# A change to a kernel

A Trainium2 kernel in Tile. Each change is traced through the code before it is run; then its result is given, and at the end why.

## The inputs

From the reference program:

~~~python
D_MODEL = 1024
BATCH = 1
SEQ = 1024
DEPTH = 1
RET_HEADS = 4
RET_DK = 256
RET_DV = 512
RET_CHUNK = 128
RET_QK_W = RET_HEADS * RET_DK
RET_V_W = RET_HEADS * RET_DV
ATT_GROUPS = ((128, 1), (512, 4), (2048, 16))
N_ATT_GROUPS = len(ATT_GROUPS)
ATT_HEADS_PER_GROUP = 4
ATT_HEAD_DIM = 128
ATT_GROUP_W = ATT_HEADS_PER_GROUP * ATT_HEAD_DIM
N_ATT_HEADS = N_ATT_GROUPS * ATT_HEADS_PER_GROUP
REL_BUCKETS = 32
REL_MAX_DIST = 2048
D_FF = 4 * D_MODEL
N_BRANCHES = 2
RMS_EPS = 1e-6
GN_EPS = 1e-5
ROPE_BASE = 10000.0
IN_SIZES = ([RET_QK_W, RET_QK_W, RET_V_W, RET_V_W]
            + [ATT_GROUP_W] * (3 * N_ATT_GROUPS)
            + [D_MODEL] * N_BRANCHES)
IN_COLS = sum(IN_SIZES)
IN_OFFSETS = [sum(IN_SIZES[:i + 1]) for i in range(len(IN_SIZES) - 1)]
kernel_name = "hybrid_retention_dilated_attn_block"
_drawn_inputs = setup_inputs
def setup_inputs(seed: int = 0) -> dict:
    key = jax.random.key(seed)
    ks = jax.random.split(key, 18)
    nrm = jax.random.normal
    f32 = jnp.float32
    return {
        "x": nrm(ks[0], (BATCH, SEQ, D_MODEL), f32),
        "c": nrm(ks[1], (BATCH, D_MODEL), f32),
        "w_ada": nrm(ks[2], (DEPTH, D_MODEL, 6 * D_MODEL), f32) * D_MODEL ** -0.5,
        "b_ada": nrm(ks[3], (DEPTH, 6 * D_MODEL), f32) * 0.02,
        "norm1_g": 1.0 + 0.02 * nrm(ks[4], (DEPTH, D_MODEL), f32),
        "w_in": nrm(ks[5], (DEPTH, D_MODEL, IN_COLS), f32) * D_MODEL ** -0.5,
        "rel_bias": nrm(ks[6], (REL_BUCKETS, N_ATT_HEADS), f32) * 0.5,
        "ret_gn_g": 1.0 + 0.02 * nrm(ks[7], (DEPTH, RET_V_W), f32),
        "ret_gn_b": 0.02 * nrm(ks[8], (DEPTH, RET_V_W), f32),
        "w_ret_out": nrm(ks[9], (DEPTH, RET_V_W, D_MODEL), f32) * RET_V_W ** -0.5,
        "w_att_out": nrm(ks[10], (DEPTH, ATT_GROUP_W, D_MODEL), f32) * ATT_GROUP_W ** -0.5,
        "w_o": nrm(ks[11], (DEPTH, D_MODEL, D_MODEL), f32) * D_MODEL ** -0.5,
        "norm2_g": 1.0 + 0.02 * nrm(ks[12], (DEPTH, D_MODEL), f32),
        "w_ff1": nrm(ks[13], (DEPTH, D_MODEL, D_FF), f32) * D_MODEL ** -0.5,
        "w_ff2": nrm(ks[14], (DEPTH, D_FF, D_MODEL), f32) * D_FF ** -0.5,
        "norm_f_g": 1.0 + 0.02 * nrm(ks[15], (D_MODEL,), f32),
    }
def setup_inputs(seed=0):
    import zlib
    import numpy as np
    out = dict(_drawn_inputs(seed))
    spreads = {}
    factors = {'norm1_g': 5.291,
     'ret_gn_g': 21.418,
     'ret_gn_b': 21.525,
     'norm2_g': 13.749,
     'norm_f_g': 21.063,
     'rel_bias': 14.762}
    for name, (base, spread) in spreads.items():
        noise = np.random.default_rng([zlib.crc32(name.encode()), seed]).standard_normal(out[name].shape)
        drawn = base * np.exp(spread * noise) if base else spread * noise
        out[name] = __import__('jax').numpy.asarray(drawn.astype(out[name].dtype))
    for name, factor in factors.items():
        out[name] = (out[name] * factor).astype(out[name].dtype)
    return out
~~~

## The kernel

This version passes the check below. Parts that the changes do not touch are left out, as marked.

~~~python
import itertools
import math
from contextlib import ExitStack
import numpy as np
import concourse.bass as bass
import concourse.tile as tile
from concourse import mybir
from concourse._compat import with_exitstack
F32 = mybir.dt.float32
F32R = mybir.dt.float32r
AF = mybir.ActivationFunctionType
ALU = mybir.AluOpType
# ... lines 13 to 111 left out
def block_kernel(ctx, tc, io, stop=None, dbg=None):
# ... lines 113 to 168 left out
    ORDER = ("11", "s1", "s3", "s2", "12", "22", "s4")
# ... lines 170 to 234 left out
        def run(self, items, sums, before=lambda q, n: None, after=lambda q, n: None, ahead=lambda q, n: False,
                rate=lambda q: 9, between=lambda q, n: None):
# ... lines 237 to 757 left out
    def u_place(i, part, j):
        name = f"uw{part}{i}{j}"
        return whl.tile([P, 1024], F32R, tag="w" + part, name=name) if i % 2 == 0 else x4(name, F32R)
    def u_block(i, blk, j):
        s, b = USEQ[i][0], ("11", "12", "21", "22").index(blk)
# ... lines 763 to 852 left out
    def more_values(ahead):
# ... lines 854 to 871 left out
        def pair_load(q):
            for part in (1, 2):
                a_load(q, part)
# ... lines 875 to 893 left out
        for i in range(len(USEQ)):
# ... lines 895 to 911 left out
            for p in range(4):
# ... lines 913 to 922 left out
                if i == last:
                    BA.prep((0, ORDER[p]))
# ... lines 925 to 955 left out
                t = x4(f"xa{name}{m}", F32R)
                XA[name, m] = t[:, :512], t[:, 512:]
            hi, lo = XA[name, m]
            nc.scalar.copy(hi, r)
            late_low(lambda lo=lo, r=r, hi=hi: nc.vector.tensor_sub(lo, r, fv(hi)))
    r_pairs = [("r", t, h) for h in range(H) for t in "qk"]
    a_pairs = [("a", g, p) for p in range(2) for g in range(3)]
    g_pairs = [("g", i) for i in range(len(GATES) // 2)]
    k_pairs = [("k", 2, p) for p in range(2)]
    s_pairs = [("s", i) for i in range(H * 3 // 4)]
    PAIRS = [{"r": r_pairs, "a": a_pairs, "g": g_pairs, "k": k_pairs, "s": s_pairs}[i].pop(0)
             for i in "rargrarkrargrarkgagasss"]
    MOD0 = 16 * len(ORDER) + 4
    NA = len(PAIRS)
    OA = {}
    def a_load(q, part):
        pair = PAIRS[q]
        src = io[{"g": "w_gate2", "a": "w_aq", "k": "w_ak2", "s": "w_rg2"}.get(pair[0]) or f"w_r{pair[1]}"]
        i = 2 * pair[1] + pair[2] if pair[0] == "a" else pair[-1]
        if q == 0 or q % 2 == 0 and part == 2:
            r = x4(f"wa{q}{part}")
        else:
            r = wraw.tile([P, 1024], F32, tag="raw", name=f"wa{q}{part}")
        nc.sync.dma_start(r, src[2 * i + part - 1])
        BA.raw[q, part] = r
    def a_place(kind, name):
        return x4(name, F32R) if kind == "x" else whl.tile([P, 1024], F32R, tag=kind, name=name)
    def a_two(name):
        t = x4(name)
        return t.rearrange("p (a b) -> p a b", a=2)
    pairs = {}
    def a_temps(name, i):
        if i == 0:
            pairs[name] = a_two(name)
        return pairs[name][:, i]
    def a_out(q, n, x, y=None):
        pair = PAIRS[q]
        if q not in OA:
            OA[q] = [x4(f"qa{q}{i}") for i in range(2)]
        i, t = int(n[0]) - 1, int(n[1]) - 1
        o, view = OA[q][i][:, 512 * t:512 * t + 512], lambda z: z
        if pair[0] in "ak" and pair[1] == 1:
            o = OA[q][i].rearrange("p (r n i) -> p r n i", r=4, n=2)[:, :, t, :]
            view = lambda z: z.rearrange("p (i r) -> p r i", r=4)
        elif pair[0] in "ak" and pair[1] == 2:
            o = OA[q][i].rearrange("p (r i) -> p r i", r=8)[:, :, 64 * t:64 * t + 64]
            view = lambda z: z.rearrange("p (i r) -> p r i", r=8)
        f = {"g": AF.Sigmoid, "s": AF.Silu}.get(pair[0], AF.Copy)
        if y is None:
            nc.scalar.activation(o, view(x), f)
        else:
            (nc.vector.tensor_add if n == "12" else nc.vector.tensor_sub)(o, view(x), view(y))
            if pair[0] in "gs":
                nc.scalar.activation(o, o, f)
        if n in ("12", "21"):
            if pair[0] == "g":
                dst = gate_d[GATES[2 * pair[1] + i]]
            elif pair[0] == "a":
                dst = aq_d[pair[2], pair[1], i]
            elif pair[0] == "k":
                dst = ak_d[pair[2], i]
            elif pair[0] == "s":
                dst = srg_d[2 * pair[1] + i]
            else:
                return
            nc.sync.dma_start(dst, OA[q][i])
    def rotate(q):
        _, t, h = PAIRS[q]
        u, v = BA.t[q]
        for hf in range(2):
            hs = slice(512 * hf, 512 * hf + 512)
            x1, x2, cos, sin = OA[q][0][:, hs], OA[q][1][:, hs], cs[:, 0, hs], cs[:, 1, hs]
            for f, o, x, y in ((nc.vector.tensor_mul, u, x2, sin), (nc.vector.tensor_mul, v, x1, sin),
                               (nc.vector.tensor_mul, x1, x1, cos), (nc.vector.tensor_mul, x2, x2, cos),
                               (nc.vector.tensor_sub, x1, x1, u), (nc.vector.tensor_add, x2, x2, v)):
                f(o, x, y)
                yield
        for i in range(2):
            nc.sync.dma_start(qk_d[h][:, 2 * (t == "k") + i], OA[q][i])
    gate_d = [dram.tile([P, S], F32, name=f"gated{i}") for i in range(16)]
# ... lines 1036 to 1043 stand in the diff
            t = cs[:, i % 2]
            if i > 1:
                m = G1 + i - 2
                nc.vector.scalar_tensor_tensor(t, t, 1.0, cb, op0=ALU.mult, op1=ALU.mult, accum_out=mods[:, m:m + 1])
            if i < NV:
                nc.sync.dma_start(t, io["w_ada"][G1 + i])
            if i == NV + 1:
                m = mods[:, G1:G1 + NV]
                nc.vector.tensor_add(m, m, vec[:, VC_BADA + G1:VC_BADA + G1 + NV])
    def queries_keys(ahead):
        for _ in range(4):
            copy_block()
        sums = [(q, n) for q in range(NA) for n in ORDER][4:]
        def before(q, n):
            if n == ORDER[0] and q + 2 < NA:
                for part in (1, 2):
                    a_load(q + 2, part)
        turns = []
        def after(q, n):
            if q == 0 and n == "22":
                gn_signs()
            if q == 3 and n == "22":
                nc.sync.dma_start(decay, io["decay"])
            if n in ("s1", "s2", "12"):
                copy_block()
            if turns:
                next(turns[0], None) or None
            if n == ORDER[-1] and PAIRS[q][0] == "r":
# ... lines 1072 to 1078 stand in the diff
            if q == NA - 1 and n == "12":
                v_base_load(0)
            if q == NA - 1 and n in ("12", "22"):
                v_w(0, int(n == "22"))
                v_low(0, int(n == "22"))
        BA.run([(q, n) for q in range(NA) for n in ORDER], sums, before, after, lambda q, n: n == "s2", lambda q: 1 if q == 0 else 2)
        while turns:
            drain(turns.pop())
        values(ahead)
    VPLAN = {"11": ("11", 1, "a"), "12": ("21", 1, "b"), "s1": ("t1", 1, "c"), "s2": ("t2", -1, "a"),
             "s3": ("t3", -1, "a"), "22": ("t4", -1, "a"), "s4": ("22", 1, "c")}
    VSEQ = [(hp, n) for hp in range(2) for n in VPLAN if n not in ("11", "12")]
    V = {"post": []}
    def v_place(i, part, j):
        name = f"vw{part}{i}{j}"
        return whl.tile([P, 1024], F32R, tag="w" + part, name=name) if i % 3 == 1 else x4(name, F32R)
    def v_load(i):
        hp, n = VSEQ[i]
        for j in range(2):
            lo = V["w", i, j] = v_place(i, "l", j)
            nc.sync.dma_start(fv(lo), wv_d[n][2 * hp + j])
    def v_w(i, j):
        lo, hi, sign = V["w", i, j], v_place(i, "h", j), float(VPLAN[VSEQ[i][1]][1])
        nc.scalar.activation(hi, fv(lo), AF.Copy, scale=sign)
        V["w", i, j] = hi, lo
        V["low", i, j] = lo, hi, sign
    def v_low(i, j):
        lo, hi, sign = V.pop(("low", i, j))
        if sign > 0:
            nc.vector.tensor_sub(lo, fv(lo), fv(hi))
        else:
            nc.vector.scalar_tensor_tensor(lo, fv(lo), -1.0, fv(hi), op0=ALU.mult, op1=ALU.subtract)
    def v_mm(i, p):
        hp, n = VSEQ[i]
        x, _, bank = VPLAN[n]
        new = n == "s1"
        if new:
            V["ps", bank, p] = ps_s(f"v{bank}{hp}{p}")
        for m in range(4):
            xh, xl = (t[:, p * P:p * P + P] for t in XA[x, m])
            wh, wl = (t[:, 512 * (m % 2):512 * (m % 2) + 512] for t in V["w", i, m // 2])
            mm3([V["ps", bank, p]], (xh, xl), [(wh, wl)], new and m == 0, m == 3, True)
    def v_post(i, p):
        hp, n = VSEQ[i]
        ps = V["ps", VPLAN[n][2], p]
        if n == "s1":
            V["r", p] = x4(f"vr{hp}{p}", F32R)
        r1, r2 = (fv(V["r", p])[:, 512 * j:512 * j + 512] for j in range(2))
        if n == "s2":
            nc.scalar.copy(r1, ps)
            return
        if n == "s1":
            nc.scalar.mul(r2, ps, -1.0)
            return
        t = V["r", p].rearrange("p (a b) -> p a b", a=2)
        if n != "s4" and i > len(VSEQ) - 4:
            t = x4(f"vo{i}{p}", F32R).rearrange("p (a b) -> p a b", a=2)
        elif n != "s4":
            t = wraw.tile([P, 2, DV], F32R, tag="raw", name=f"vo{i}{p}")
        if n == "22":
            nc.scalar.mul(t[:, 0], ps, -1.0)
            nc.vector.scalar_tensor_tensor(t[:, 1], ps, -1.0, fv(t[:, 0]), op0=ALU.mult, op1=ALU.subtract)
        else:
            src, dst = {"s3": (r2, r2), "s4": (r1, r2)}[n]
            (nc.vector.tensor_sub if n == "s3" else nc.vector.tensor_add)(dst, src, ps)
            nc.scalar.copy(t[:, 0], dst)
            nc.vector.tensor_sub(t[:, 1], dst, fv(t[:, 0]))
        blk = {"s4": "12", "s3": "22", "22": "21"}[n]
        nc.sync.dma_start(v_d[2 * hp + int(blk[0]) - 1][:, p + 4 * (int(blk[1]) - 1)], fv(t))
    def v_base(hp, p):
        V["ps", "a", p] = ps_s(f"va{hp}{p}")
        nc.scalar.copy(V["ps", "a", p], V["m", hp, p // 2][:, 512 * (p % 2):512 * (p % 2) + 512])
    def v_base_load(hp):
        for j in range(2):
            V["m", hp, j] = t = x4(f"vm{hp}{j}")
            nc.sync.dma_start(t.rearrange("p (a b) -> p a b", a=2), m11_d[hp][:, 2 * j:2 * j + 2])
    def values(ahead):
        last = len(VSEQ) - 1
        for i, (hp, n) in enumerate(VSEQ):
            if i + 2 <= last:
                v_load(i + 2)
            for p in range(4):
                v_mm(i, p)
                if V["post"]:
                    v_post(*V["post"].pop())
                V["post"].append((i, p))
                if i == 3 and p == 0:
                    v_base_load(1)
                if n == "s1" and p > 0:
                    v_base(hp, p - 1)
                if n == "s2" and p == 0:
                    v_base(hp, 3)
                if p < 2 and i < last:
                    v_w(i + 1, p)
                    if p:
                        v_low(i + 1, 0)
# ... lines 1175 to 1181 stand in the diff
                    first["release"]()
                if i == last - 1 and p in (1, 2):
                    jit_qk(p - 1)
                if i == last - 1 and p == 3:
                    ahead(2)
                if i == last and p == 0:
                    for m in range(4):
                        nc.gpsimd.dma_start(hh[2 * m][:, 512:], h12_d[m][:, 0])
                        nc.gpsimd.dma_start(hl[2 * m][:, 512:], h12_d[m][:, 1])
        v_post(*V["post"].pop())
        open_ret()
        chunk_tiles()
        for g in (1, 2):
            fetch(g)
        for i in range(2):
            R["s", i] = [R["p"].tile([P, 2, DV], F32R, name=f"state{n}{i}") for n in "hl"]
        R["state"] = R["p"].tile([P, 2, DV], F32, name="state")
        banks(False, True)
        hd["sT0"] = ps_s("sT00")
    steps.add(first_values, manual=True)
    steps.add(more_values, manual=True)
    steps.add(queries_keys, manual=True)
    RGW, n = [], 0
    for g in range(NG):
        RGW += [g - (g > 1)] * (n < 8 * len(RGW) + 1 <= n + RG[g // NC][g % NC])
        n += RG[g // NC][g % NC]
    for h in range(H):
        for c in range(NC):
            steps.add((lambda h, c: lambda ahead, *w: chunk(h, c, ahead, *w))(h, c),
                      ([wsplit(io["w_rg"][RGW.index(NC * h + c)])] if NC * h + c in RGW else []),
                      manual=True)
    A = {}
    att_ctx = ExitStack()
    right_ctx = ExitStack()
    def open_att():
        ret_ctx.close()
        r0.close()
        A["r1"] = right_ctx.enter_context(tc.tile_pool(name="right1", bufs=1, side="right", reuse_waits="tile"))
        A["p"] = att_ctx.enter_context(tc.tile_pool(name="att", bufs=1, reuse_waits="tile"))
    def ring(name, dt=F32R):
        return A["p"].tile([P, 1024], dt, tag="ring", bufs=8, name=name)
    GW = (1920, 1536, 1024)
    def pslice(g, t, blk):
        if g == 0:
            return (t[:, 0:128], 1) if blk == 0 else (t[:, 128 + 256 * (blk - 1):128 + 256 * blk], 2)
        if g == 1:
            r, n = blk // 2, blk % 2
            return (t[:, 384 * r:384 * r + 128], 1) if n == 0 else (t[:, 384 * r + 128:384 * r + 384], 2)
        return t[:, 128 * blk:128 * (blk + 1)], 1
    def tok(g, blk):
        return slice(128 * blk, 128 * blk + 128)
    def keys(g, blk):
        if g == 0 and blk > 0 or g == 1 and blk % 2 == 1:
            return slice(128 * (blk - 1), 128 * (blk + 1))
        return tok(g, blk)
    def by_blocks(ps, g):
        v = flat(ps)
        if g == 1:
            return v.rearrange("p (n i r) -> p r n i", n=2, r=4)
        if g == 2:
            return v.rearrange("p (i r) -> p r i", r=8)
        return v
    def shaped(t, g):
        if g == 1:
            return t.rearrange("p (r n i) -> p r n i", r=4, n=2)
        if g == 2:
            return t.rearrange("p (r i) -> p r i", r=8)
        return t
    SB = {
        0: [[1, 2], [3, 4], [5, 6], [7, 0]],
        1: [[1, 3], [5, 7], [0, 2, 4, 6]],
        2: [[0, 1, 2, 3], [4, 5, 6, 7]],
    }
    def bias_load(pair):
        bt = A["p"].tile([P, 1280], F32, tag="bias", name=f"bias{pair}")
        A["bias"] = bt
        for g in range(3):
            for a in range(2):
                src = bias_d[g][2 * pair + a]
                if g < 2:
# ... lines 1262 to 1716 left out
    def r_x_load(i):
        n, c = RSEQ[i]
        b = RPLAN[n][0]
        for m in range(4):
            h = 2 * c + m // 2
            src = y_d[h][:, YB.index(b)] if b in YB else yt_d[b][h]
# ... lines 1723 to 1751 left out
    def r_place(i, part, s):
        name = f"rw{part}{i}{s}"
        if i == 0:
            return G["p"].tile([P, 1024], F32R, tag="g0", bufs=8, name=name)
        if i % 3 == 1:
            return whl.tile([P, 1024], F32R, tag="w" + part, name=name)
# ... lines 1758 to 1935 left out
    def w1_load(q, part):
        if q < 2:
            t = G["p"].tile([P, 1024], F32, tag="g1", bufs=8, name=f"w1r{q}{part}")
        elif q < 3:
            t = wraw.tile([P, 1024], F32, tag="raw", name=f"w1r{q}{part}")
        else:
            t = G["p"].tile([P, 1024], F32, tag="g0", bufs=8, name=f"w1r{q}{part}")
        nc.sync.dma_start(t, io["w_ff1"][2 * q + part - 1])
        BF.raw[q, part] = t
# ... lines 1945 to 1974 left out
    def a_sums(q, part):
        e, o = M["out", q]
        r = A["r1"].tile([P, 2, 512], F32, tag="att", bufs=8, name=f"as{q}{part}")
        if part == 0:
# ... lines 1979 to 1985 left out
        nc.sync.dma_start(xs_d[q // 4][:, 3 + 2 * part:5 + 2 * part, q % 4], r)
# ... lines 1987 to 2001 left out
    def ff1(ahead):
# ... lines 2003 to 2079 left out
        for q in (3, 4):
            for part in (1, 2):
                w1_load(q, part)
# ... lines 2083 to 2087 left out
        sums = [(q, n) for q in range(2, NQ) for n in ORDER if (q, n) not in ((2, "11"), (2, "12"))]
# ... lines 2089 to 2091 left out
        def before(q, n):
            if q > 2 and n == ORDER[0] and q + 2 < NQ:
                for part in (1, 2):
                    w1_load(q + 2, part)
# ... lines 2096 to 2099 left out
        late.update({(q + 1, n): (q, part) for q in range(3, 4 * NS) for part, n in enumerate(("11", "s1"))})
# ... lines 2101 to 2131 left out
    def b_raw(c, b, s):
# ... lines 2133 to 2135 left out
        nc.sync.dma_start(t, io["w_ff2s"][(4 * c + ("11", "12", "21", "22").index(b)) * 2 + s])
# ... lines 2137 to 2460 left out
~~~

## The check

Each version is built for the chip and then run in the instruction-level simulator with its race detector on. The run must end, and the outputs must be finite and agree with the reference within bounds. A version can fail by a data race, a semaphore race, a deadlock, NaN or inf, wrong values, a read of memory that it has not written, or a refusal by the build. The simulator fills memory that was never written with NaN and refuses most reads of bytes that still belong to an earlier tile. Tile gives a tile its slot at its first write; tiles of one tag take their slots in the order in which the code first writes them, while other ready work may be reordered; a deadlock over slots is found when the kernel is built.

## Change 1, to the kernel above

~~~diff
--- before.py
+++ after.py
@@ -1036,8 +1036,8 @@
     BA = Blocks("qa", XA, ["x"] * 4 + ["wh", "wl"] * 3, lambda kind: True, a_place, a_two, a_temps, a_out)
     NV = 32
     turn = {"n": 0, "i": 0}
-    def mod_turn():
-        turn["n"] += 1
+    def mod_turn(part=1):
+        turn["n"] += part
         while turn["i"] < NV + 2 and 4 * turn["n"] > 7 * turn["i"]:
             i = turn["i"]
             turn["i"] += 1
@@ -1072,7 +1072,7 @@
                 while turns:
                     drain(turns.pop())
                 turns.append(rotate(q))
-            if q * len(ORDER) + ORDER.index(n) >= MOD0:
+            if q * len(ORDER) + ORDER.index(n) >= MOD0 and q < NA - 1:
                 mod_turn()
             if q == NA - 1 and n in ("s1", "s4"):
                 v_load(n == "s4")
@@ -1175,7 +1175,7 @@
                 if p == 2 and i < last:
                     v_low(i + 1, 1)
                 if i > 1:
-                    mod_turn()
+                    mod_turn(0.6)
                 if i == last - 2 and p == 2:
                     fetch(0)
                 if i == last - 2 and p == 3:
~~~

### Trace

1. The diff, hunk by hunk.
   - Hunk 1: `mod_turn` takes `part=1` and adds it to `turn["n"]`. Its body touches `cs[:, i % 2]`, `cb`, `mods`, `vec` and DMAs of `w_ada`.
   - Hunk 2: the call in `queries_keys` now also requires `q < NA - 1`, so the last pair makes no turns.
   - Hunk 3: the call in `values` adds 0.6 for each (i, p) with i > 1.

2. Counts of the old version. `PAIRS` follows the string "rargrarkrargrarkgagasss".
   - The string splits as rarg, rark, rarg, rark, gaga, sss: 4·5 + 3 = 23 letters, so NA = 23.
   - `len(ORDER)` = 7 and `MOD0 = 16*7+4 = 116`. The indices run from 0 to 160.
   - Old turns in `queries_keys`: 116 to 160, which is 45.
   - `VSEQ` holds 2·5 = 10 entries (s1, s2, s3, 22, s4, twice). With i from 2 to 9 and p from 0 to 3, `values` makes 32 calls. The old total is 77.

3. Does the loop still reach its end? The condition for trip i is `4*n > 7*i`, with i up to NV+1 = 33, so n must exceed 57.75.
   - Old: 77 > 57.75, so it finished.
   - New in `queries_keys`: indices 116 to 153 (q = 16 with ORDER index 4, up to q = 21), which is 38 turns.
   - New in `values`: 32·0.6 = 19.2. The total is 57.2.
   - 4·57.2 = 228.8, and 7·33 = 231. The test 228.8 > 231 is false, so trip i = 33 does not run from these calls.
   - For i = 32: 7·32 = 224 < 228.8, so trip 32 does run.

4. What trip 33 does. `NV + 1` = 33 satisfies both `if i > 1` and `if i == NV + 1`.
   - It runs `scalar_tensor_tensor(t, t, 1.0, cb, ..., accum_out=mods[:, m:m + 1])` with m = G1+31, the last modulation column.
   - It then runs `tensor_add(m, m, vec[...])`, the b_ada bias for all NV columns. Both would be missing.

5. Is the call count right? `after(q, n)` might run for fewer or more entries than NA·7.
   - `BA.run` is given `[(q, n) for q in range(NA) for n in ORDER]` as items and `sums` with the first four removed. The body of `run` is left out.
   - `MOD0 = 16*7+4` counts indices within q, and `after` uses names such as `q == NA - 1 and n == "22"`, so it runs once per item. ORDER[4] is "12", so q = 16 gives "12", "22", "s4": 3 turns. q = 17 to 21 gives 35. The sum of 38 stands.
   - In `values` the call stands under `if i > 1` inside the loop over p: the neighbouring lines `if p == 2 and i < last`, `if i == last - 2 and p == 2` sit at the same indent. So 8·4 = 32 calls.

6. Could the `while` catch up otherwise, since several trips may run in one call? It depends only on n, so the last trip run is the largest i with 7i < 228.8, namely 32. Floating error in the repeated 0.6 is far below the 2.2 margin.
   - A later call of `mod_turn` in the left-out lines could close the gap. The diff shows both calls it changes, and the old total of 77 needed no later call. The printed lines show none.

7. What is the state of the last column? Column m = G1+31 is written only in trip 33, as the `accum_out` of trips 2 to 33 covers G1 to G1+31 once each.
   - The allocation of `mods`, and any memset of it, is left out. Columns below G1 belong to other code.
   - With no other writer, the column remains unwritten SBUF. `mods` as a tile has other columns written, so the tile has its slot and the build has no ground to refuse a read.
   - A later consumer of the modulation (with `w_ada` 6·1024 columns in 48 blocks, G1 = 16 fits 32 columns for the gate, shift and scale of the later parts) meets never-written bytes there. A simulator that tracks memory never written would report the read or carry NaN.

8. Other places. The trips in `values` come later than before, so `cs` is used longer. `rotate` reads `cs[:, 0, hs]` and `cs[:, 1, hs]` for the "r" pairs, whose last is q = 14. Its generator is advanced once per `after`, and "rarkg" leaves 14 items before 116; 12 yields plus the tail fit. The start at 116 is unchanged, so this closes. The DMA into `t` and the reading of it are ordered by Tile as accesses of one tile.
   - Slot order: turns moved out of q = 22 allocate no tiles, so a slot cycle is unlikely.

9. Weighing. The certain fault is the missing last trip: one column of `mods` is never written and the b_ada bias is never added. The unwritten column would be met first, as NaN filled memory: either a refused read of unwritten bytes or NaN spreading. As the simulator is described as filling such memory with NaN, and a never-written read is a class of its own, the forecast is the read of unwritten memory, with NaN and wrong values behind it.

Verdict before the run: it reads memory that it has not written, or goes out of bounds (chance of passing: 4 in 100).

### Result

The version read memory that it had not written, or went out of bounds.

~~~text
RuntimeError: Attempt to read data for sbuf tensor mods_73 (id: 8) accessed memory that's partially uninitialized
~~~

## Trying a fix

Steps 3, 4 and 7 found it: 57.2 turns stay below 57.75, so trip 33 never writes column G1+31, which fits "partially uninitialized" in `mods_73`. The increment 0.6 must rise; 0.875 also completes the trips before `fetch(0)`, while q = 22 still makes no turns.

~~~diff
--- before.py
+++ after.py
@@ -1176,5 +1176,5 @@
                     v_low(i + 1, 1)
                 if i > 1:
-                    mod_turn(0.6)
+                    mod_turn(0.875)
                 if i == last - 2 and p == 2:
                     fetch(0)
~~~

After 38 turns, 23 calls add 20.125: 4·58.125 = 232.5 exceeds 231, so trip 33 runs at i = 7, p = 2, before `fetch(0)` and the release. All 32 columns and their bias are then written. The fraction is exact in binary. No tile is added. The remaining risk is a reader or a slot order in left-out lines that the pause in q = 22 disturbs, but the original finished only ten calls earlier. Chance of passing: 91 in 100.

The patched version passed the check.

The run confirms that the reweighted calls finish the modulation; the patched version was not run on a chip. The patch cures the fault and keeps the pause in q = 22, but gives up part of the slower spread: no trip is left after i = 7, p = 2. "The increment 0.6 must rise" is too strong: restoring the seven turns of q = 22 would give 64.2 and also reach trip 33.

## Why change 1 failed

The deciding rule is the kernel's own condition in `mod_turn`, `4 * turn["n"] > 7 * turn["i"]`; no rule of the chip enters. Before the change 45 + 32 = 77 turns gave a surplus of 19.25, so no call had to be counted closely. By the code a chip would be harmed too: the column would hold leftover bytes and the bias of all 32 columns would be missing.

The trace in hindsight. The forecast was right, and the count of step 3 decided it.

Step 8 has a false count: "leaves 14 items before 116". The last "r" pair is q = 14, whose last item is index 104, so 11 items, 105 to 115, precede 116. "12 yields plus the tail fit" is off as well: the twelfth advance falls at 116, ahead of `mod_turn` in `after`, and the stores follow at 117. The conclusion holds, since the last read of `cs` is still issued before the first load into it.

Steps 5, 6 and 7 rested on left-out lines: the body of `run`, any further caller, and the allocation of `mods`. "G1 = 16" in step 7 is a guess. Step 5 also misquotes the code: the printed lines have `if q == 3 and n == "22"` and `if q == NA - 1 and n in ("12", "22")`, not `q == NA - 1 and n == "22"`; the count of 38 does not rest on it. The failing run shows that nothing else had written all of what was read, and the patched version shows that the turns alone suffice to write it.

To carry over. When a change reweights or drops calls that drive a progress counter, total the counter over all remaining calls and compare it with the threshold of the last trip, especially if that trip writes a final column or applies a closing bias.
